# Layer with gated recurrence, causal pooling, convolutional FFN and embedding gate

A Trainium2 kernel in raw Bass, and a series of changes to it. Each change is traced through the code, then its result is given.

The kernel takes the sequence in two blocks of 1024 tokens, with a `Fori` over blocks on SP, PE, ACT and DVE. SP streams weight panels through a ring of four buffers; ACT rounds each panel to its high part and DVE subtracts to get the low part, counted by `panel_hi` and `panel_lo`. PE writes each job to one of four PSUM slots, handed back through `slot_free`. `H` holds the residual stream, and in the mixing phase its first tiles serve as the work tiles `G`, `PO`, `R`, `I`, `S` and `T`. A finished block that is not the last is scaled and sent out of `H` at the start of the next one, ordered by `out_ready` and `out_written`.

## The inputs

The reference program's inputs, by name, type and shape:

~~~text
x: float32 [1, 2048, 1024]
p: float32 [1, 1, 2048, 256]
g_mix: float32 [1, 1024]
w_in: float32 [1, 1024, 1536]
w_conv_lru: float32 [1, 4, 512]
b_conv_lru: float32 [1, 512]
w_a: float32 [1, 8, 64, 64]
b_a: float32 [1, 512]
w_x: float32 [1, 8, 64, 64]
b_x: float32 [1, 512]
lam: float32 [1, 512]
w_pool: float32 [1, 4, 128, 128]
b_pool: float32 [1, 512]
pool_scale: float32 [1, 512]
w_out: float32 [1, 1024, 1024]
g_ffn: float32 [1, 1024]
w_up: float32 [1, 1024, 6144]
w_conv_ffn: float32 [1, 3, 6144]
b_conv_ffn: float32 [1, 6144]
w_down: float32 [1, 3072, 1024]
g_ple: float32 [1, 1024]
w_ple_gate: float32 [1, 1024, 1024]
b_ple_gate: float32 [1, 1024]
w_ple_proj: float32 [1, 256, 1024]
g_final: float32 [1024]
~~~

## The kernel

This version passes the check below. Parts that the changes do not touch are left out, as marked.

~~~python
from contextlib import ExitStack, contextmanager
import concourse.bass as bass
from concourse import mybir
F32 = mybir.dt.float32
F32R = mybir.dt.float32r
ALU = mybir.AluOpType
ACT = mybir.ActivationFunctionType
P = 128
SEQ, D = 2048, 1024
BLOCK = 1024
BLOCKS = SEQ // BLOCK
BANK = 512
HALVES = BLOCK // BANK
DT = D // P
GROUPS = 4
WINDOWS = (2, 4, 8, 16)
HALO_POOL = 16
LRU_TAPS, FFN_TAPS = 4, 3
HALO_LRU, HALO_FFN = LRU_TAPS - 1, FFN_TAPS - 1
LRU_C = 8.0
EPS = 1e-6
FF = 3 * D
PLE_TILES = 2
CHUNK = 8
CHUNKS = FF // P // CHUNK
KP = 4
PANEL = KP * P
RING = 4
WIDE = BLOCK + HALO_POOL
# ... lines 30 to 32 left out
    def job(name, n_panels):
        nonlocal used
        jobs[name] = len(ends)
        panels[name] = used
        used += n_panels
        ends.append(used)
# ... lines 39 to 69 left out
JOBS, PANELS, ENDS = plan()
NJ, NP = len(ENDS), ENDS[-1]
CJ, CP = 3 * CHUNK, 6 * CHUNK
assert NJ % RING == 0 and NP % RING == 0 and CJ % RING == 0 and CP % RING == 0
POOL_ORDER = (0, 2, 3, 1)
Y_ORDER = [t for m in range(GROUPS) for t in (GROUPS + POOL_ORDER[m], m)]
COLS = {}
def _cols():
    at = 0
    for name, n in (("g_mix", DT), ("g_ffn", DT), ("g_ple", DT), ("g_final", DT), ("w_lru", LRU_TAPS * GROUPS),
                    ("b_lru", GROUPS), ("b_a", GROUPS), ("b_x", GROUPS), ("lam", GROUPS), ("b_pool", GROUPS),
                    ("pool_scale", GROUPS), ("b_gate", DT), ("ffn", CHUNKS * CHUNK * 2 * (FFN_TAPS + 1))):
        COLS[name] = at
        at += n
    return at
NPAR = _cols()
CHUNK_PAR = CHUNK * 2 * (FFN_TAPS + 1)
X_SQUARES = {3: range(0, 3), 4: range(3, 6), 5: range(6, 8)}
U_BLOCK = (CHUNKS + 2) * DT
class Chain:
    def __init__(self, eng, sem, per_block):
        self.eng, self.sem, self.per_block = eng, sem, per_block
        self.base, self.k = 0, 0
    def mark(self, ins):
        ins.then_inc(self.sem, 1)
        self.k += 1
        return self.base + self.k
    def link(self, ins):
        self.eng.wait_ge(self.sem, self.mark(ins))
    def block(self, b, before):
        self.base, self.k = b * self.per_block + before, 0
    def end(self):
        assert self.k == self.per_block, ("chain per block", self.k)
    @contextmanager
    def loop(self, c, n, per_iter):
        base, k = self.base, self.k
        self.base = base + c * per_iter
        yield
        assert self.k - k == per_iter, ("chain per iteration", self.k - k)
        self.base, self.k = base, k + n * per_iter
def build(nc, xT, pT, wpan, par_d, outT):
    with ExitStack() as ctx:
        def sb(name, shape, dt=F32):
            return ctx.enter_context(nc.sbuf_tensor(name, shape, dt))
        def sem(name):
            return ctx.enter_context(nc.semaphore(name))
        H = sb("H", [P, DT, BLOCK])
        Uhi = sb("Uhi", [P, DT, BLOCK], F32R)
        Ulo = sb("Ulo", [P, DT, BLOCK], F32R)
        Y_A = sb("Y_A", [P, DT // 2, BLOCK], F32R)
        with nc.sbuf_tensor("XQ", [P, DT // 2, BLOCK], F32) as XQ:
            pass
        Y_B = sb("Y_B", [P, DT // 2, BLOCK], F32R)
        with nc.sbuf_tensor("XN", [P, DT, BLOCK], F32) as XN:
            pass
        Ylo = sb("Ylo", [P, DT, BLOCK], F32R)
        WG = sb("WG", [P, WIDE])
        WV = sb("WV", [P, WIDE])
        AG = sb("AG", [P, WIDE])
        AV = sb("AV", [P, WIDE])
        RS = sb("RS", [P, BLOCK])
# ... lines 131 to 149 left out
        slot = [ctx.enter_context(nc.psum_tensor(f"slot{i}", [P, BLOCK], F32)) for i in range(RING)]
        G, PO, R, I, S, T = (H[:, k, :] for k in range(6))
        X_tiles = [XQ[:, 2, :]] + [H[:, 6, :]] * (GROUPS - 1)
        def yhi(k):
            return (Y_A if k < DT // 2 else Y_B)[:, k % (DT // 2), :]
        par_in = sem("par_in")
# ... lines 156 to 167 left out
        zl_ready, xc_sum, xc_ready = sem("zl_ready"), sem("xc_sum"), sem("xc_ready")
        xh_ready, gates_in = sem("xh_ready"), sem("gates_in")
        tanh_ready, decay_ready, onemin_ready = sem("tanh_ready"), sem("decay_ready"), sem("onemin_ready")
        mult_ready, gelu_ready, asq_ready = sem("mult_ready"), sem("gelu_ready"), sem("asq_ready")
        y_raw, y_hi, y_ready = sem("y_raw"), sem("y_hi"), sem("y_ready")
        pooled_raw, pooled_hi, pool_in = sem("pooled_raw"), sem("pooled_hi"), sem("pool_in")
        ug_ready, uv_ready = sem("ug_ready"), sem("uv_ready")
# ... lines 175 to 178 left out
        out_ready = sem("out_ready")
        out_written = [sem(f"out_written{i}") for i in range(4)]
        dve_chain, act_chain = sem("dve_chain"), sem("act_chain")
        sp_dve, sp_act = sem("sp_dve"), sem("sp_act")
        def rms_tile(n):
            return RS[:] if n < 3 else XQ[:, 1, :]
        def col(name, i):
            return par[:, COLS[name] + i:COLS[name] + i + 1]
        def taps(tile, j, stream, t):
            i = (2 * j + stream) * (FFN_TAPS + 1) + t
            return tile[:, i:i + 1]
        def job_count(b, j):
            return b * NJ + j + 1
        def free_count(b, j):
            return b * (NJ // RING) + j // RING + 1
        x_tiles = xT.rearrange("(k p) (b t) -> b p k t", p=P, t=BLOCK)
        p_tiles = pT.rearrange("(k p) (b t) -> b p k t", p=P, t=BLOCK)
        out_tiles = outT.rearrange("(k p) (b t) -> b p k t", p=P, t=BLOCK)
        panel_groups = wpan.rearrange("(g s) p c -> g s p c", s=RING)
        GROUPS_OF_PANELS = NP // RING
        AHEAD = 2
        block = ctx.enter_context(nc.Block())
        @block.sync
        def _(sync):
            def x_load(b, tile, sems):
                for q in range(4):
                    sync.dma_start(tile[:, 2 * q:2 * q + 2, :], x_tiles[b, :, 2 * q:2 * q + 2, :]
                                   ).then_inc(sems[q], 16)
            def panel_group(b, g, static_g=None):
                for s in range(RING):
                    sync.wait_ge(panel_lo, (b * GROUPS_OF_PANELS + g) * RING + (s + 1 - RING))
                    sync.dma_start(raw[s][:], panel_groups[g if static_g is None else static_g, s]
                                   ).then_inc(panel_in[s], 16)
            sync.dma_start(par[:], par_d).then_inc(par_in, 16)
            for s in range(RING):
                sync.dma_start(XN[:, 2 * s:2 * s + 2, :], x_tiles[0, :, 2 * s:2 * s + 2, :]).then_inc(x_in[s], 16)
                if s < 2:
                    for n in (2 * s, 2 * s + 1):
                        sync.dma_start(raw[n][:], panel_groups[0, n]).then_inc(panel_in[n], 16)
            for g in range(1, AHEAD):
                panel_group(0, g)
            with sync.Fori(0, BLOCKS) as b:
                mix_groups = PANELS[("out", 0)] // RING
                with sync.Fori(AHEAD, mix_groups + 1) as g:
                    panel_group(b, g)
                sync.wait_ge(y_ready, b * DT + DT)
                x_load(b, H, x_again)
                ffn_groups = PANELS[("pg", 0)] // RING
                with sync.Fori(mix_groups + 1, ffn_groups + 1) as g:
                    panel_group(b, g)
                sync.wait_ge(f_ready, b * (CHUNKS * CHUNK) + CHUNKS * CHUNK)
                for k, tile in enumerate((WG, WV)):
                    sync.dma_start(tile[:, 0:BLOCK], p_tiles[b, :, k, :]).then_inc(p_in, 16)
                with sync.If(b < BLOCKS - 1):
                    sync.wait_ge(jobs_done, job_count(b, JOBS[("down", CHUNKS - 1, DT - 1)]))
                    x_load((b + 1) % BLOCKS, XN, x_in)
                with sync.Fori(ffn_groups + 1, GROUPS_OF_PANELS) as g:
                    panel_group(b, g)
                for g in range(AHEAD):
                    panel_group(b, GROUPS_OF_PANELS + g, g)
                for q in range(4):
                    for m in (2 * q, 2 * q + 1):
                        sync.wait_ge(out_ready, b * DT + m + 1)
                        sync.dma_start(out_tiles[b, :, m, :], H[:, m, :]).then_inc(out_written[q], 16)
            for q in range(4):
                sync.wait_ge(out_written[q], (BLOCKS + 1) * 32)
        @block.gpsimd
        def _(pool):
            for q in range(4):
                pool.sem_inc(out_written[q], 32)
        @block.tensor
        def _(pe):
# ... lines 251 to 266 left out
            def projection(b, j, n, rhs, tiles, ready=None, at=0, block_jobs=None, block_panels=None):
                pe.wait_ge(slot_free[j % RING], (b * (NJ // RING) if block_jobs is None else block_jobs) + j // RING + 1)
                bp = b * NP if block_panels is None else block_panels
                for i in range(0, tiles, KP):
                    mm = panel_products(bp, n + i // KP, j, rhs, i, min(KP, tiles - i),
                                        i == 0, i + KP >= tiles, ready)
                mm.then_inc(jobs_done, 1)
            def u(k):
                return Uhi[:, k, :], Ulo[:, k, :]
            def y(k):
                return yhi(k), Ylo[:, k, :]
            def p_tile(k):
                return Y_A[:, k, :], Y_A[:, PLE_TILES + k, :]
            def stat(b, n):
                j = JOBS[f"stat{n}"]
                if n:
                    pe.wait_ge(ss_added, b * (3 * (DT - 1)) + n * (DT - 1))
                else:
                    pe.wait_ge(xss_added, (b + 1) * (DT - 1))
                pe.wait_ge(slot_free[j % RING], free_count(b, j))
                for h in range(HALVES):
                    t = slice(h * BANK, (h + 1) * BANK)
                    mm = pe.matmul(slot[j % RING][:, t], means[:], AV[:, t] if n else XQ[:, 0, t],
                                   start=True, stop=True)
                mm.then_inc(jobs_done, 1)
            def small(b, name, i, tile, m, ready):
                n, j = PANELS[("a", m)], JOBS[(name, m)]
                pe.wait_ge(panel_lo, b * NP + n + 1)
                pe.wait_ge(ready, b * GROUPS + m + 1)
                pe.wait_ge(slot_free[j % RING], free_count(b, j))
                hi, lo = y(tile)
                w = slice(i * P, (i + 1) * P)
# ... lines 299 to 305 left out
            def first_of_block(b):
                return lambda k: (u_ready, b * U_BLOCK + k + 1)
            def u_valid(b, c):
                return lambda k: (u_ready, b * U_BLOCK + (c + 1) * DT + k + 1)
# ... lines 310 to 352 left out
        def _(act):
            def split(b, first, last, after=None, base=None):
                bp, bg, bj = base or (b * NP, b * (NP // RING), b * NJ)
                if after is not None and last > first:
                    act.wait_ge(jobs_done, bj + after + 1)
                for n in range(first, last):
                    act.wait_ge(panel_in[n % RING], (bg + n // RING) * 16 + 16)
                    nc.scalar.activation(whi[n % RING][:], raw[n % RING][:], ACT.Copy).then_inc(panel_hi, 1)
            def refill(b, j, base=None):
                split(b, (ENDS[j - 1] if j else 0) + RING, ENDS[j] + RING, j, base)
            def load_table(function):
                at = (ACT.Ln, ACT.Sigmoid, ACT.Sqrt, ACT.Gelu_apprx_tanh).index(function)
                nc.scalar.activation(table_first[:, at:at + 1], eps_t[:], function)
            def norm_tile(b, n, m, g, ready):
                act.wait_ge(*ready)
                if g is not None:
                    nc.scalar.activation(Uhi[:, m, :], H[:, m, :], ACT.Copy, scale=g).then_inc(u_hi, 1)
                if m >= 2:
                    act.wait_ge(ss_added, b * (3 * (DT - 1)) + (n - 1) * (DT - 1) + m - 1)
                nc.scalar.activation((AG if m else AV)[:, 0:BLOCK], H[:, m, :], ACT.Square).then_inc(sq_ready, 1)
            def x_square(b, m):
                if m % 2 == 0:
                    act.wait_ge(x_in[m // 2], b * 16 + 16)
                if m >= 4:
                    act.wait_ge(xss_added, b * (DT - 1) + m - 3)
                nc.scalar.activation(XQ[:, (m - 1) % 3 + 1 if m else 0, :], XN[:, m, :], ACT.Square
                                     ).then_inc(xsq_ready, 1)
            def x_hi(b, m):
                if m % 2 == 0:
                    act.wait_ge(x_in[m // 2], b * 16 + 16)
                nc.scalar.activation(Uhi[:, m, :], XN[:, m, :], ACT.Copy, scale=col("g_mix", m)).then_inc(u_hi, 1)
            def rms(b, n):
                j = JOBS[f"stat{n}"]
                load_table(ACT.Ln)
                act.wait_ge(jobs_done, job_count(b, j) + (n < 2))
                r = rms_tile(n)
                nc.scalar.activation(r, slot[j % RING][:], ACT.Ln, bias=eps_t[:]).then_inc(ln_ready, 1)
                act.wait_ge(ln_ready, b * 4 + n + 1)
                nc.scalar.activation(r, r, ACT.Exp, scale=-0.5).then_inc(rms_ready, 1)
            act.wait_ge(par_in, 16)
            lam = par[:, COLS["lam"]:COLS["lam"] + GROUPS]
            nc.scalar.activation(sp[:, 0:GROUPS], lam, ACT.Abs).then_inc(sp_act, 1)
            act.wait_ge(sp_act, 1)
            nc.scalar.activation(sp[:, 0:GROUPS], sp[:, 0:GROUPS], ACT.Exp, scale=-1.0).then_inc(sp_act, 1)
            x_hi(0, 0)
            split(0, 0, 2)
            x_hi(0, 1)
            for m in range(2):
                x_square(0, m)
            x_hi(0, 2)
            split(0, 2, RING)
            x_hi(0, 3)
            for m in range(2, 4):
                x_square(0, m)
            for m in range(4, DT):
                x_hi(0, m)
                x_square(0, m)
            act.wait_ge(zeroed, 1)
            act.wait_ge(sp_dve, 1)
            with act.Fori(0, BLOCKS) as b:
                rms(b, 0)
                for m in range(GROUPS):
                    X = X_tiles[m]
                    jl, jp, ja, jx, jg, jo = (JOBS[(n, m)] for n in ("L", "P", "a", "x", "G", "pool"))
                    refill(b, jl)
                    act.wait_ge(zl_ready, b * GROUPS + m + 1)
                    nc.scalar.activation(X, WG[:, HALO_LRU:HALO_LRU + BLOCK], ACT.Identity,
                                         bias=col("b_lru", m), scale=col("w_lru", 4 * m + 3)).then_inc(xc_sum, 1)
                    act.wait_ge(xc_ready, b * GROUPS + m + 1)
                    nc.scalar.activation(yhi(2 * m + 1), X, ACT.Copy).then_inc(xh_ready, 1)
                    refill(b, jp)
                    refill(b, jg)
                    load_table(ACT.Sigmoid)
                    if m == 0:
                        for q in range(4):
                            act.wait_ge(out_written[q], b * 32 + 32)
                    act.wait_ge(jobs_done, job_count(b, ja))
                    nc.scalar.activation(R, slot[ja % RING][:], ACT.Sigmoid, bias=col("b_a", m)
                                         ).then_inc(slot_free[ja % RING], 1)
                    act.wait_ge(jobs_done, job_count(b, jx))
                    nc.scalar.activation(I, slot[jx % RING][:], ACT.Sigmoid, bias=col("b_x", m)
                                         ).then_inc(slot_free[jx % RING], 1)
                    act.wait_ge(slot_free[ja % RING], free_count(b, ja) + 1)
                    nc.scalar.activation(S, R, ACT.Tanh, scale=decay[:, m:m + 1]).then_inc(tanh_ready, 1)
                    nc.scalar.activation(R, R, ACT.Exp, scale=ndecay[:, m:m + 1]).then_inc(decay_ready, 1)
                    act.wait_ge(decay_ready, b * GROUPS + m + 1)
                    nc.scalar.activation(T, R, ACT.Square).then_inc(asq_ready, 1)
                    act.wait_ge(pooled_raw, b * GROUPS + m + 1)
                    g = POOL_ORDER[m]
                    src = AV if g % 2 == 0 else AG
                    nc.scalar.activation(yhi(2 * m), src[:, HALO_POOL:WIDE], ACT.Copy).then_inc(pooled_hi, 1)
                    load_table(ACT.Sqrt)
                    act.wait_ge(onemin_ready, b * GROUPS + m + 1)
                    nc.scalar.activation(S, S, ACT.Sqrt).then_inc(mult_ready, 1)
                    load_table(ACT.Gelu_apprx_tanh)
                    act.wait_ge(slot_free[jg % RING], free_count(b, jg) + 1)
                    nc.scalar.activation(G, G, ACT.Gelu_apprx_tanh).then_inc(gelu_ready, 1)
                    act.wait_ge(jobs_done, job_count(b, jo))
                    nc.scalar.activation(PO, slot[jo % RING][:], ACT.Identity, bias=pbs[:, g:g + 1],
                                         scale=col("pool_scale", g)).then_inc(slot_free[jo % RING], 1)
                    refill(b, jo)
                    act.wait_ge(slot_free[jo % RING], free_count(b, jo) + 1)
                    nc.scalar.activation(yhi(2 * m), PO, ACT.Copy).then_inc(y_hi, 1)
                    act.wait_ge(y_raw, b * GROUPS + m + 1)
                    nc.scalar.activation(yhi(2 * m + 1), S, ACT.Copy).then_inc(y_hi, 1)
                for m in range(DT):
                    j = JOBS[("out", m)]
                    refill(b, j)
                    norm_tile(b, 1, m, col("g_ffn", m), (slot_free[j % RING], free_count(b, j) + 1))
                rms(b, 1)
                def chunk(c, last):
                    base = (b * NP + c * CP, b * (NP // RING) + c * (CP // RING), b * NJ + c * CJ)
                    pairs = b * (CHUNKS * CHUNK) + c * CHUNK
                    at = c * CHUNK_PAR + COLS["ffn"]
                    nc.scalar.copy(cpar_act[:], par[:, bass.ds(at, CHUNK_PAR)]).then_inc(act_chain, 1)
                    act.wait_ge(act_chain, b * CHUNKS + c + 1)
                    for j in range(CHUNK):
                        refill(b, JOBS[("gate", 0, j)], base)
                        act.wait_ge(ug_ready, pairs + j + 1)
                        nc.scalar.activation(AG[:, 0:BLOCK], WG[:, HALO_FFN:HALO_FFN + BLOCK], ACT.Identity,
                                             bias=taps(cpar_act, j, 0, 3), scale=taps(cpar_act, j, 0, 2)
                                             ).then_inc(g_sum, 1)
                        act.wait_ge(g_conv, pairs + j + 1)
                        nc.scalar.activation(AG[:, 0:BLOCK], AG[:, 0:BLOCK], ACT.Gelu_apprx_tanh).then_inc(g_act, 1)
                        refill(b, JOBS[("val", 0, j)], base)
                        act.wait_ge(uv_ready, pairs + j + 1)
                        nc.scalar.activation(AV[:, 0:BLOCK], WV[:, HALO_FFN:HALO_FFN + BLOCK], ACT.Identity,
                                             bias=taps(cpar_act, j, 1, 3), scale=taps(cpar_act, j, 1, 2)
                                             ).then_inc(v_sum, 1)
                        act.wait_ge(f_raw, pairs + j + 1)
                        nc.scalar.activation(yhi(j), AV[:, 0:BLOCK], ACT.Copy).then_inc(f_hi, 1)
                    for m in range(DT):
                        j = JOBS[("down", 0, m)]
# ... lines 486 to 492 left out
                for k, tile in enumerate((WG, WV)):
                    if k == 0:
                        act.wait_ge(jobs_done, job_count(b, JOBS[("down", CHUNKS - 1, DT - 1)]))
                        act.wait_ge(p_in, b * 32 + 32)
                    nc.scalar.activation(yhi(k), tile[:, 0:BLOCK], ACT.Copy).then_inc(p_hi, 1)
                rms(b, 2)
                for m in range(DT):
                    jg, jp = JOBS[("pg", m)], JOBS[("pp", m)]
                    refill(b, jg)
                    act.wait_ge(slot_free[jg % RING], free_count(b, jg) + 1)
                    nc.scalar.activation(WG[:, 0:BLOCK], WG[:, 0:BLOCK], ACT.Sigmoid, bias=col("b_gate", m)
                                         ).then_inc(sg_ready, 1)
# ... lines 505 to 518 left out
        def _(dve):
            v = nc.vector
            chain = Chain(dve, dve_chain, DVE_PER_BLOCK)
            def f32(ap):
                return ap.bitcast(F32)
            def split(first, last, bp):
                for n in range(first, last):
                    dve.wait_ge(panel_hi, bp + n + 1)
                    v.tensor_tensor(wlo[n % RING][:], raw[n % RING][:], f32(whi[n % RING][:]), ALU.subtract
                                    ).then_inc(panel_lo, 1)
            def refill(j, bp):
                split((ENDS[j - 1] if j else 0) + RING, ENDS[j] + RING, bp)
            def scaled_out(b, j, dst, bj=None, bs=None):
                dve.wait_ge(jobs_done, (b * NJ if bj is None else bj) + j + 1)
                v.tensor_tensor(dst, slot[j % RING][:], RS[:], ALU.mult).then_inc(slot_free[j % RING], 1)
                dve.wait_ge(slot_free[j % RING], (b * (NJ // RING) if bs is None else bs) + j // RING + 2)
            def norm_tile(b, n, m, g):
                if g is not None:
                    dve.wait_ge(u_hi, b * (3 * DT) + n * DT + m + 1)
                    v.scalar_tensor_tensor(Ulo[:, m, :], H[:, m, :], g, f32(Uhi[:, m, :]), ALU.mult, ALU.subtract
                                           ).then_inc(u_ready, 1)
                if m:
                    dve.wait_ge(sq_ready, b * (3 * DT) + (n - 1) * DT + m + 1)
                    if m >= 2:
                        dve.wait_ge(ss_added, b * (3 * (DT - 1)) + (n - 1) * (DT - 1) + m - 1)
                    v.tensor_tensor(AV[:, 0:BLOCK], AV[:, 0:BLOCK], AG[:, 0:BLOCK], ALU.add).then_inc(ss_added, 1)
            def x_sum(b, m):
                dve.wait_ge(xsq_ready, b * DT + m + 1)
                if m >= 2:
                    dve.wait_ge(xss_added, b * (DT - 1) + m - 1)
                v.tensor_tensor(XQ[:, 0, :], XQ[:, 0, :], XQ[:, (m - 1) % 3 + 1, :], ALU.add).then_inc(xss_added, 1)
            def x_lo(b, m):
                dve.wait_ge(u_hi, b * (3 * DT) + m + 1)
                v.scalar_tensor_tensor(Ulo[:, m, :], XN[:, m, :], col("g_mix", m), f32(Uhi[:, m, :]),
                                       ALU.mult, ALU.subtract).then_inc(u_ready, 1)
            def rstd(b, n):
                j = JOBS[f"stat{n}"]
                t = AV[:, 0:BLOCK]
                dve.wait_ge(rms_ready, b * 4 + n + 1)
                r = rms_tile(n)
                v.scalar_tensor_tensor(t, slot[j % RING][:], eps_t[:], r, ALU.add, ALU.mult
                                       ).then_inc(slot_free[j % RING], 1)
                dve.wait_ge(slot_free[j % RING], free_count(b, j) + 1)
                chain.link(v.scalar_tensor_tensor(t, t, -0.5, r, ALU.mult, ALU.mult))
                return chain.mark(v.scalar_tensor_tensor(r, t, 1.5, r, ALU.add, ALU.mult))
# ... lines 564 to 579 left out
            dve.wait_ge(sp_act, 2)
            chain.link(v.tensor_scalar(z, e, 2.0, None, ALU.add))
            chain.link(v.reciprocal(z, z))
            chain.link(v.tensor_tensor(z, z, e, ALU.mult))
            chain.link(v.tensor_tensor(z2, z, z, ALU.mult))
            chain.link(v.tensor_scalar(q, z2, 1.0 / 17, None, ALU.mult))
            for d in (15, 13, 11, 9, 7, 5, 3):
                chain.link(v.scalar_tensor_tensor(q, q, 1.0 / d, z2, ALU.add, ALU.mult))
            chain.link(v.scalar_tensor_tensor(q, q, 1.0, z, ALU.add, ALU.mult))
            chain.link(v.tensor_scalar(q, q, 2.0, None, ALU.mult))
            chain.link(v.tensor_scalar(neg, lam, -1.0, 0.0, ALU.mult, ALU.max))
            chain.link(v.tensor_tensor(q, q, neg, ALU.add))
            chain.link(v.tensor_scalar(decay[:], q, LRU_C, None, ALU.mult))
            chain.link(v.tensor_scalar(ndecay[:], q, -LRU_C, None, ALU.mult))
            v.tensor_tensor(pbs[:], par[:, COLS["b_pool"]:COLS["b_pool"] + GROUPS],
                            par[:, COLS["pool_scale"]:COLS["pool_scale"] + GROUPS], ALU.mult).then_inc(sp_dve, 1)
            x_lo(0, 2)
            split(2, RING, 0)
            x_lo(0, 3)
            for m in range(2, 4):
                x_sum(0, m)
            for m in range(4, DT):
                x_lo(0, m)
                x_sum(0, m)
            chain.link(v.memset(ratio[:], 1.0))
            for g, w in enumerate(WINDOWS):
                for t in range(w - 1):
                    chain.link(v.memset(ratio[:, g * HALO_POOL + t:g * HALO_POOL + t + 1], w / (t + 1.0)))
            before = chain.k
            def outputs():
                for m in range(DT):
                    v.scalar_tensor_tensor(H[:, m, :], H[:, m, :], col("g_final", m), rms_tile(3), ALU.mult, ALU.mult
                                           ).then_inc(out_ready, 1)
            with dve.Fori(0, BLOCKS) as b:
                chain.block(b, before)
                bp = b * NP
                dve.wait_ge(dve_chain, rstd(b, 0))
                for m in range(GROUPS):
                    X = X_tiles[m]
                    jl, jp, ja, jx, jg, jo = (JOBS[(n, m)] for n in ("L", "P", "a", "x", "G", "pool"))
                    halo = halo_lru[:, m * HALO_LRU:(m + 1) * HALO_LRU]
                    v.tensor_copy(WG[:, 0:HALO_LRU], halo)
                    scaled_out(b, jl, WG[:, HALO_LRU:HALO_LRU + BLOCK])
                    v.tensor_copy(halo, WG[:, BLOCK:BLOCK + HALO_LRU]).then_inc(zl_ready, 1)
                    refill(jl, bp)
                    dve.wait_ge(xc_sum, b * GROUPS + m + 1)
                    for t in (2, 1, 0):
                        tap = v.scalar_tensor_tensor(X, WG[:, t:t + BLOCK], col("w_lru", 4 * m + t), X,
                                                     ALU.mult, ALU.add)
                        if t:
                            chain.link(tap)
                        else:
                            tap.then_inc(xc_ready, 1)
                    dve.wait_ge(xh_ready, b * GROUPS + m + 1)
                    v.tensor_tensor(Ylo[:, 2 * m + 1, :], X, f32(yhi(2 * m + 1)), ALU.subtract
                                    ).then_inc(gates_in, 1)
                    g = POOL_ORDER[m]
                    halo = halo_pool[:, g * HALO_POOL:(g + 1) * HALO_POOL]
                    v.tensor_copy(WV[:, 0:HALO_POOL], halo)
                    scaled_out(b, jp, WV[:, HALO_POOL:WIDE])
                    chain.link(v.tensor_copy(halo, WV[:, BLOCK:WIDE]))
                    refill(jp, bp)
                    if m == 0:
                        with dve.If(b > 0):
                            outputs()
                    refill(jg, bp)
                    src, dst, w = WV, AG, 1
                    while w < WINDOWS[g]:
                        chain.link(v.tensor_tensor(dst[:, 2 * w:WIDE], src[:, 2 * w:WIDE], src[:, w:WIDE - w], ALU.add))
                        src, dst, w = dst, (AV if dst is AG else AG), 2 * w
                    chain.link(v.tensor_tensor(src[:, HALO_POOL:2 * HALO_POOL], src[:, HALO_POOL:2 * HALO_POOL],
                                               ratio[:, g * HALO_POOL:(g + 1) * HALO_POOL], ALU.mult))
                    v.scalar_tensor_tensor(dst[:, HALO_POOL:WIDE], src[:, HALO_POOL:WIDE], 1.0 / w,
                                           WV[:, HALO_POOL:WIDE], ALU.mult, ALU.subtract).then_inc(pooled_raw, 1)
                    if m == 0:
                        dve.wait_ge(out_written[0], b * 32 + 32)
                        scaled_out(b, jg, G)
                    dve.wait_ge(slot_free[jx % RING], free_count(b, jx) + 1)
                    input_gated = chain.mark(v.tensor_tensor(I, I, X, ALU.mult))
                    dve.wait_ge(tanh_ready, b * GROUPS + m + 1)
                    dve.wait_ge(asq_ready, b * GROUPS + m + 1)
                    v.scalar_tensor_tensor(S, T, 1.0, S, ALU.add, ALU.mult).then_inc(onemin_ready, 1)
                    dve.wait_ge(pooled_hi, b * GROUPS + m + 1)
                    v.tensor_tensor(Ylo[:, 2 * m, :], dst[:, HALO_POOL:WIDE], f32(yhi(2 * m)), ALU.subtract
                                    ).then_inc(pool_in, 1)
                    dve.wait_ge(dve_chain, input_gated)
                    dve.wait_ge(mult_ready, b * GROUPS + m + 1)
                    chain.link(v.tensor_tensor(I, I, S, ALU.mult))
                    dve.wait_ge(decay_ready, b * GROUPS + m + 1)
                    chain.link(v.tensor_tensor_scan(S, R, I, state[:, m:m + 1], ALU.mult, ALU.add))
                    chain.link(v.tensor_copy(state[:, m:m + 1], S[:, BLOCK - 1:BLOCK]))
                    if m:
                        scaled_out(b, jg, G)
                    dve.wait_ge(gelu_ready, b * GROUPS + m + 1)
                    v.tensor_tensor(S, S, G, ALU.mult).then_inc(y_raw, 1)
                    refill(jo, bp)
                    dve.wait_ge(y_hi, b * DT + 2 * m + 1)
                    v.tensor_tensor(Ylo[:, 2 * m, :], PO, f32(yhi(2 * m)), ALU.subtract).then_inc(y_ready, 1)
                    dve.wait_ge(y_hi, b * DT + 2 * m + 2)
                    v.tensor_tensor(Ylo[:, 2 * m + 1, :], S, f32(yhi(2 * m + 1)), ALU.subtract
                                    ).then_inc(y_ready, 1)
                v.memset(ratio[:], 1.0)
                for m in range(DT):
                    j = JOBS[("out", m)]
                    dve.wait_ge(jobs_done, job_count(b, j))
                    if m % 2 == 0:
                        dve.wait_ge(x_again[m // 2], b * 16 + 16)
                    v.tensor_tensor(H[:, m, :], slot[j % RING][:], H[:, m, :], ALU.add
                                    ).then_inc(slot_free[j % RING], 1)
                    refill(j, bp)
                    norm_tile(b, 1, m, col("g_ffn", m))
                ffn_scale = rstd(b, 1)
                def chunk(c, last):
                    bp_c, bj, bs = b * NP + c * CP, b * NJ + c * CJ, b * (NJ // RING) + c * (CJ // RING)
                    pairs = b * (CHUNKS * CHUNK) + c * CHUNK
                    v.tensor_copy(cpar_dve[:], par[:, bass.ds(c * CHUNK_PAR + COLS["ffn"], CHUNK_PAR)])
                    chain.link(v.tensor_copy(halo_c[:], halo_ffn[:, bass.ds(c, 1), :]))
                    def f_lo(j):
                        dve.wait_ge(f_hi, pairs + j + 1)
                        v.tensor_tensor(Ylo[:, j, :], AV[:, 0:BLOCK], f32(yhi(j)), ALU.subtract
                                        ).then_inc(f_ready, 1)
                    def conv(j, stream, work, acc, ready, summed):
                        jj = JOBS[(("gate", "val")[stream], 0, j)]
                        i = (2 * j + stream) * HALO_FFN
                        v.tensor_copy(work[:, 0:HALO_FFN], halo_c[:, i:i + HALO_FFN])
# ... lines 705 to 718 left out
                    for j in range(CHUNK):
                        conv(j, 0, WG, AG, ug_ready, g_sum).then_inc(g_conv, 1)
                        chain.link(conv(j, 1, WV, AV, uv_ready, v_sum))
                        dve.wait_ge(g_act, pairs + j + 1)
                        v.tensor_tensor(AV[:, 0:BLOCK], AG[:, 0:BLOCK], AV[:, 0:BLOCK], ALU.mult).then_inc(f_raw, 1)
                    f_lo(CHUNK - 1)
                    v.tensor_copy(halo_ffn[:, bass.ds(c, 1), :], halo_c[:])
                    for m in range(DT):
                        jj = JOBS[("down", 0, m)]
                        dve.wait_ge(jobs_done, bj + jj + 1)
                        v.tensor_tensor(H[:, m, :], slot[jj % RING][:], H[:, m, :], ALU.add
                                        ).then_inc(slot_free[jj % RING], 1)
                        refill(jj, bp_c)
                        if last:
# ... lines 733 to 743 left out
                for m in range(DT):
# ... lines 745 to 749 left out
                    v.tensor_tensor(WV[:, 0:BLOCK], slot[jp % RING][:], WG[:, 0:BLOCK], ALU.mult
                                    ).then_inc(slot_free[jp % RING], 1)
                    refill(jp, bp)
                    dve.wait_ge(slot_free[jp % RING], free_count(b, jp) + 1)
                    v.tensor_tensor(H[:, m, :], H[:, m, :], WV[:, 0:BLOCK], ALU.add).then_inc(h_done, 1)
                    norm_tile(b, 3, m, None)
                    if m in X_SQUARES:
# ... lines 757 to 766 left out
DVE_PER_BLOCK = 125
DVE_PER_CHUNK = 25
# ... lines 769 to 775 left out
    def put(first, w, tiles, m):
        for n, k in enumerate(tiles):
            out[first + n // KP, :, n % KP, :] = w[k, :, m * P:(m + 1) * P]
# ... lines 779 to 799 left out
def pack_parameters(i):
    import numpy as np
    def tiles(a):
        return np.asarray(a).reshape(-1, P).T
    ffn = np.stack([*np.asarray(i["w_conv_ffn"])[0], np.asarray(i["b_conv_ffn"])[0]])
    ffn = ffn.reshape(FFN_TAPS + 1, 2, CHUNKS, CHUNK, P).transpose(4, 2, 3, 1, 0).reshape(P, -1)
    w_lru = np.asarray(i["w_conv_lru"])[0].reshape(LRU_TAPS, GROUPS, P).transpose(2, 1, 0).reshape(P, -1)
    return np.concatenate([tiles(i["g_mix"]), tiles(i["g_ffn"]), tiles(i["g_ple"]), tiles(i["g_final"]), w_lru,
                           tiles(i["b_conv_lru"]), tiles(i["b_a"]), tiles(i["b_x"]), tiles(i["lam"]),
                           tiles(i["b_pool"]), tiles(i["pool_scale"]), tiles(i["b_ple_gate"]), ffn], axis=1)
def kernel(**inputs):
# ... lines 811 to 820 left out
    args = [nc.dram_tensor(n, a.shape, mybir.dt.from_np(a.dtype), kind="ExternalInput").ap()
            for n, a in arrays.items()]
    args.append(nc.dram_tensor("outT", (D, SEQ), F32, kind="ExternalOutput").ap())
# ... lines 824 to 827 left out
~~~

## The check

Each version is built for the chip and then run in the instruction-level simulator with its race detector on. The run must end, and the outputs must be finite and agree with the reference within bounds. A version can fail by a data race (a PSUM bank conflict among them), a semaphore race, a deadlock, NaN or inf, wrong values, a read of memory that it has not written, or a refusal by the build. The simulator fills memory that was never written with NaN and refuses most reads of bytes that still belong to an earlier tile.

## Change 1, to the kernel above

~~~diff
--- before.py
+++ after.py
@@ -196,7 +196,7 @@
         out_tiles = outT.rearrange("(k p) (b t) -> b p k t", p=P, t=BLOCK)
         panel_groups = wpan.rearrange("(g s) p c -> g s p c", s=RING)
         GROUPS_OF_PANELS = NP // RING
-        AHEAD = 2
+        AHEAD = 3
         block = ctx.enter_context(nc.Block())
         @block.sync
         def _(sync):
@@ -652,6 +652,8 @@
                     v.scalar_tensor_tensor(dst[:, HALO_POOL:WIDE], src[:, HALO_POOL:WIDE], 1.0 / w,
                                            WV[:, HALO_POOL:WIDE], ALU.mult, ALU.subtract).then_inc(pooled_raw, 1)
                     if m == 0:
+                        with dve.If(b > 0):
+                            outputs()
                         dve.wait_ge(out_written[0], b * 32 + 32)
                         scaled_out(b, jg, G)
                     dve.wait_ge(slot_free[jx % RING], free_count(b, jx) + 1)
~~~

The change raises `AHEAD` from 2 to 3 and adds a call of `outputs()` under `dve.If(b > 0)` before the `out_written[0]` wait. Two things are to be checked: whether every `panel_lo` count awaited by the trailing `panel_group` calls is reached in each block, and whether each `H[:, m, :]` is scaled exactly once per block before its output DMA.

`panel_group` waits for `panel_lo` at its panel's index plus one minus `RING`. With `AHEAD = 3` the trailing calls ask for counts up to `(b + 1) * NP + 8`. After block 0, block 1's first refills supply them. In the last block `refill` reaches only `bp + ENDS[-1] + RING`, which is `2 * NP + 4`, so the third group's counts are not posted by that block's refills. That fault lies at the kernel's end.

At `b = 1` DVE calls `outputs()` after `refill(jp, bp)` and again after `pooled_raw`, so each `H[:, m, :]` is scaled twice. The first call's `out_ready` lets SP start the DMA out of `H[:, 0, :]`, and the second call begins by writing that tile.

DVE's wait for `out_written[0]` at 64 stands after the second call; so far it has waited only for block 0's 32. Three groups also put panels 0 to 11 ahead of the output DMAs on SP, so the panels DVE has split by then say nothing about those reads. The write races with the DMA's read, long before the last block's tail.

Verdict: it fails with a data race.

Result: the version failed with a data race.

~~~text
RaceCondition: Single-core race (core 0)
WRITE(H) without proper synchronization with prior op READ(H) that updates out_written0 to 48, but this WRITE only waited on out_written0 >= 32. The prior op is SDMA packets on HWDGE queue of SP (qSPDynamicHW) engines 0,1,2,3,4,5,6,7,8,9,10,11,12,13,14,15 (#239 on engine 0).
Prior Instruction I-339 :  SP DMACopy wait:S[out_ready]>=R[SP_tmp_336] out=[dt.float32@outT_set:R[SP_tmp_132][[2048, 128], [1, 1024]], R64[SP_bcreg1_lo:SP_bcreg1_hi]] in=[dt.float32@H_set:[[8192, 128], [1, 1024]], R64[SP_bcreg1_lo:SP_bcreg1_hi]] queue=qSPDynamicHW mode=Copy oob_is_err=True cce_op=AluOpType.bypass single_packet=False ant_dge_precooked=True  update:S[out_written0]+=16
[cut]
~~~

## Change 2, to the kernel above

~~~diff
--- before.py
+++ after.py
@@ -652,6 +652,8 @@
                     v.scalar_tensor_tensor(dst[:, HALO_POOL:WIDE], src[:, HALO_POOL:WIDE], 1.0 / w,
                                            WV[:, HALO_POOL:WIDE], ALU.mult, ALU.subtract).then_inc(pooled_raw, 1)
                     if m == 0:
+                        with dve.If(b > 0):
+                            outputs()
                         dve.wait_ge(out_written[0], b * 32 + 32)
                         scaled_out(b, jg, G)
                     dve.wait_ge(slot_free[jx % RING], free_count(b, jx) + 1)
~~~

The change adds a call of `outputs()` under `dve.If(b > 0)` in the first group, after `pooled_raw` and before the `out_written[0]` wait. Two things are to be checked: whether each `H[:, m, :]` is multiplied by `g_final` and `rms_tile(3)` exactly once per block, and whether the `out_ready` counts that sync awaits match the increments so that no DMA overlaps a write.

At `b = 1` DVE calls `outputs()` after `refill(jp, bp)` and again after `pooled_raw`. Each tile of `H` is therefore scaled twice. `out_ready` rises by 16 where block 0's DMAs await 8, and the surplus satisfies block 1's waits for 9 to 16 too soon. That second fault shows only at block 1's output.

The second call meets tiles 0 and 1 first. SP requests panels 0 to 7 ahead of the output DMAs and group 2 behind them. `L`, `P` and `G` take two panels each, so `refill(jg, bp)` has needed panel 9. By the Trainium skill's "DMA: Bandwidth & Descriptors", its increments land after the earlier writes of each engine, so the output reads are over.

Tile 2 is `R`. The first call's eight DMAs raise each `out_written[q]` to 64, and ACT's Sigmoid writes `R`. DVE has waited for nothing posted from there on: `refill(b, jg)` posts its `panel_hi` ahead of the Sigmoid, and the `slot_free[jx % RING]` wait follows the call. The second call reads `H[:, 2, :]` unordered against that write: a data race.

Verdict: it fails with a data race.

Result: the version failed with a data race.

~~~text
RaceCondition: Single-core race (core 0)
READ(H) without proper synchronization with prior op WRITE(H) which is Activation instruction #488, but this READ is only synchronized with Activation instructions through #486.
Prior Instruction I-3832 : ACT Activation wait:S[jobs_done]>=R[Activation_tmp_3829] out=[dt.float32@H_set+2048:[[8192, 128], [1, 1024]]] in=[dt.float32@slot0_set:[[1024, 128], [1, 1024]], dt.float32@par_set+52:[[272, 128], [1, 1]], 1, 0] func=ActivationFunctionType.Sigmoid  update:S[slot_free0]++1
[cut]
~~~

## Change 3, to the kernel above

~~~diff
--- before.py
+++ after.py
@@ -422,10 +422,6 @@
                     nc.scalar.activation(yhi(2 * m + 1), X, ACT.Copy).then_inc(xh_ready, 1)
                     refill(b, jp)
                     refill(b, jg)
-                    load_table(ACT.Sigmoid)
-                    if m == 0:
-                        for q in range(4):
-                            act.wait_ge(out_written[q], b * 32 + 32)
                     act.wait_ge(jobs_done, job_count(b, ja))
                     nc.scalar.activation(R, slot[ja % RING][:], ACT.Sigmoid, bias=col("b_a", m)
                                          ).then_inc(slot_free[ja % RING], 1)
@@ -438,18 +434,15 @@
                     act.wait_ge(decay_ready, b * GROUPS + m + 1)
                     nc.scalar.activation(T, R, ACT.Square).then_inc(asq_ready, 1)
                     act.wait_ge(pooled_raw, b * GROUPS + m + 1)
-                    g = POOL_ORDER[m]
-                    src = AV if g % 2 == 0 else AG
+                    src = AV if m % 2 == 0 else AG
                     nc.scalar.activation(yhi(2 * m), src[:, HALO_POOL:WIDE], ACT.Copy).then_inc(pooled_hi, 1)
-                    load_table(ACT.Sqrt)
                     act.wait_ge(onemin_ready, b * GROUPS + m + 1)
                     nc.scalar.activation(S, S, ACT.Sqrt).then_inc(mult_ready, 1)
-                    load_table(ACT.Gelu_apprx_tanh)
                     act.wait_ge(slot_free[jg % RING], free_count(b, jg) + 1)
                     nc.scalar.activation(G, G, ACT.Gelu_apprx_tanh).then_inc(gelu_ready, 1)
                     act.wait_ge(jobs_done, job_count(b, jo))
-                    nc.scalar.activation(PO, slot[jo % RING][:], ACT.Identity, bias=pbs[:, g:g + 1],
-                                         scale=col("pool_scale", g)).then_inc(slot_free[jo % RING], 1)
+                    nc.scalar.activation(PO, slot[jo % RING][:], ACT.Identity, bias=pbs[:, m:m + 1],
+                                         scale=col("pool_scale", m)).then_inc(slot_free[jo % RING], 1)
                     refill(b, jo)
                     act.wait_ge(slot_free[jo % RING], free_count(b, jo) + 1)
                     nc.scalar.activation(yhi(2 * m), PO, ACT.Copy).then_inc(y_hi, 1)
~~~

The change removes three `load_table` calls and the `out_written` waits from ACT's group loop, and indexes `src`, `pbs` and `pool_scale` there by `m` instead of `POOL_ORDER[m]`. Two things are to be checked: whether `R`, `I`, `S` and `T` are written only after the output DMAs have read `H`, and whether ACT's `src` and columns match DVE's `dst` and group in every iteration.

ACT's first write into `H` in a block is the Sigmoid into `R`, and `refill(b, jg)` stands before it. SP requests panels 0 to 7 of the next block, then the eight output DMAs, then group 2. `L`, `P` and `G` take two panels each, so with `RING` ahead that refill awaits panels 8 and 9. The Trainium skill's "DMA: Bandwidth & Descriptors" says a completion increment lands after every earlier write of its engine; each of these 128-partition DMAs uses all 16. The writes to `R`, `I`, `S` and `T` still follow the output reads.

DVE ends with `dst` as `AV` for groups 0 and 2 and `AG` for 1 and 3. `POOL_ORDER` is `(0, 2, 3, 1)`, so at `m = 1` ACT takes `AG` for `AV`, and at `m = 2` the reverse. The subtract into `Ylo` absorbs that difference.

Nothing absorbs the columns. At `m = 1, 2, 3` the product belongs to groups 2, 3 and 1, as `WINDOWS[g]`, `ratio` and `Y_ORDER` have it, while `PO` takes `pool_scale` and `pbs` columns 1, 2 and 3. Three of four pooled tiles carry another group's scale and bias, so the values are wrong.

Verdict: it gives wrong values.

Result: the version gave wrong values.

~~~text
output 0 (1, 2048, 1024): relative error 8.037e-02 (under 2e-2 is asked for); farthest at (0, 1561, 862): 2.484483480453491 for 1.436880350112915
~~~
